# A change to a kernel

A Trainium2 kernel in raw Bass. Each change is traced through the code before it is run; then its result is given, and at the end why.

## The inputs

From the reference program:

~~~python
D_MODEL = 1024
BATCH = 1
SEQ = 512
DEPTH = 2
N_MIXERS = 2
SB_HEADS = 16
SB_HEAD_DIM = D_MODEL // SB_HEADS
Q_BLOCK = 128
HG_EXPAND = 128
HG_HEADS = D_MODEL // HG_EXPAND
HG_KEY_DIM = HG_EXPAND
HG_VAL_DIM = D_MODEL // HG_HEADS
HG_CHUNK = 64
D_FF = 4 * D_MODEL
N_SB = (DEPTH + N_MIXERS - 1) // N_MIXERS
N_HG = DEPTH // N_MIXERS
EPS = 1e-6
CHUNK = 64
CONV_K = 4
GLA_HEADS = 4
GLA_DK = 64
GLA_DV = 128
GLA_QK = GLA_HEADS * GLA_DK
GLA_WIDTH = GLA_HEADS * GLA_DV
GLA_GATE_RANK = 16
GLA_GATE_TEMP = 16.0
DIFF_HEADS = 4
DIFF_DH = 64
DIFF_DV = 2 * DIFF_DH
DIFF_QK = DIFF_HEADS * 2 * DIFF_DH
DIFF_WIDTH = DIFF_HEADS * DIFF_DV
MIX_WIDTH = GLA_WIDTH + DIFF_WIDTH
GLA_CONV_WIDTH = 2 * GLA_QK + GLA_WIDTH
SPLIT_SIZES = (GLA_QK, GLA_QK, GLA_WIDTH, GLA_GATE_RANK, GLA_WIDTH,
               DIFF_QK, DIFF_QK, DIFF_WIDTH, DIFF_WIDTH)
IN_WIDTH = 2 * GLA_QK + 2 * GLA_WIDTH + GLA_GATE_RANK + 2 * DIFF_QK + 2 * DIFF_WIDTH
_drawn_inputs = setup_inputs
def setup_inputs(seed=0):
    out = dict(first_inputs(seed))
    for name, value in second_inputs(seed + 1).items():
        if name != "x":
            out[name + "_2"] = value
    return out
def setup_inputs(seed=0):
    import zlib
    import numpy as np
    out = dict(_drawn_inputs(seed))
    spreads = {}
    factors = {'norm_gains': 2.988,
     'sb_q_gain': 8.0,
     'sb_k_gain': 8.0,
     'hg_norm_gain': 8.0,
     'b_ada_2': 3.701,
     'norm_g_2': 8.0,
     'w_gk_2': 3.286,
     'b_gk_2': 8.0,
     'gla_norm_g_2': 8.0,
     'qn_g_2': 8.0,
     'kn_g_2': 8.0,
     'lam_q1_2': 8.0,
     'lam_k1_2': 8.0,
     'lam_q2_2': 6.952,
     'lam_k2_2': 8.0,
     'diff_norm_g_2': 8.0}
    for name, (base, spread) in spreads.items():
        noise = np.random.default_rng([zlib.crc32(name.encode()), seed]).standard_normal(out[name].shape)
        drawn = base * np.exp(spread * noise) if base else spread * noise
        out[name] = __import__('jax').numpy.asarray(drawn.astype(out[name].dtype))
    for name, factor in factors.items():
        out[name] = (out[name] * factor).astype(out[name].dtype)
    return out
~~~

## The kernel

This version passes the check below. Parts that the changes do not touch are left out, as marked.

~~~python
import math
from contextlib import ExitStack
import numpy as np
import concourse.bass as bass
from concourse import mybir
P = 128
SEQ = 512
D_MODEL = 1024
KT = D_MODEL // P
ST = SEQ // P
D_FF = 4 * D_MODEL
FH = D_FF // 2 // P
# ... lines 13 to 16 left out
DH = 64
PAIRS = D_MODEL // P
HG_HEADS = D_MODEL // P
CHUNK = 64
NCH = SEQ // CHUNK
DIFF_HEADS = 4
# ... lines 23 to 32 left out
SILU = "silu_and_others"
# ... lines 34 to 36 left out
T_HG = T_MLP0 + 2 * (FH + 2 * KT)
# ... lines 38 to 50 left out
M_ONES, M_HEADS, M_ID, M_KEEP = range(4)
N_MATS = M_KEEP + ST
# ... lines 53 to 55 left out
SLOT = {3: 0, 1: 1, 2: 2, 0: 3}
HALF = SEQ // 2
# ... lines 58 to 70 left out
class At:
    def __init__(self, rep, j=None, body=0):
        if isinstance(j, int):
            rep, j = rep + j * body, None
        self.rep, self.j, self.body = rep, j, body
    def __add__(self, k):
        return At(self.rep + k, self.j, self.body)
    def of(self, mul, add=0):
        v = self.rep * mul + add
        return v if self.j is None else self.j * (self.body * mul) + v
    @property
    def v(self):
        return self.of(1)
    def map(self, mul, add=0):
        return At(self.rep * mul + add, self.j, self.body * mul)
def build_program(nc, stream, ada_w, x_in, vecs_in, mats_in, lvmask_in, wgk_in, y_out):
    with ExitStack() as ctx:
        def sb(name, shape, dt):
            return ctx.enter_context(nc.sbuf_tensor(name, shape, dt))
        def psum(name, shape):
            return ctx.enter_context(nc.psum_tensor(name, shape, F32))
        def sem(name):
            return ctx.enter_context(nc.semaphore(name))
        x = sb("x", [P, KT, SEQ], F32)
        h_hi = sb("h_hi", [P, KT, SEQ], F32R)
        h_lo = sb("h_lo", [P, KT, SEQ], F32R)
        raw = sb("raw", [P, RAW, KT, P], F32)
        w_hi = sb("w_hi", [P, 2, KT, P], F32R)
        w_lo = sb("w_lo", [P, 2, KT, P], F32R)
        a_hi0 = sb("a_hi0", [P, KT, SEQ], F32R)
        a_lo0 = sb("a_lo0", [P, KT, SEQ], F32R)
        vecs = sb("vecs", [P, NVEC], F32)
        mats = sb("mats", [P, N_MATS, P], F32)
        lvmask = sb("lvmask", [P, N_MASKS, P], I32)
        mod = sb("mod", [P, 2, MOD_TILES], F32)
        small = sb("small", [P, 32], F32)
        sml = sb("sml", [P, 64], F32)
        acc = sb("acc", [P, SEQ], F32)
        wgk = sb("wgk", [GATE_RANK, 2, 2 * P], F32)
# ... lines 110 to 115 stand in the diff
        def a_lo(k):
            return a_lo0[:, k] if k < KT else a_lo1[:, k - KT]
        ps_g = [psum(f"ps_g{i}", [P, SEQ]) for i in range(2)]
        ps_zt = ctx.enter_context(nc.psum_tensor("ps_zt", [P, 4, SEQ], F32))
        ps_z, ps_t = [ps_zt[:, i] for i in range(3)], ps_zt[:, 3]
# ... lines 121 to 126 stand in the diff
        whi_ready = sem("whi_ready")
        wlo_ready = sem("wlo_ready")
        tile_used = sem("tile_used")
        x_ready = sem("x_ready")
        xsq_ready = sem("xsq_ready")
        acc_ready = sem("acc_ready")
        acc_zero = sem("acc_zero")
        nstat_ready = sem("nstat_ready")
        nln_done = sem("nln_done")
        nrstd_ready = sem("nrstd_ready")
        h_tmp = sem("h_tmp")
        scaled = sem("scaled")
        hhi_ready = sem("hhi_ready")
        h_ready = sem("h_ready")
        matr_ready = sem("matr_ready")
        csil_out, csil_dram = sem("csil_out"), nc.dram_tensor("csil_dram", (1, D_MODEL), F32, kind="Internal").ap()
        y_done = sem("y_done")
        csil_act, csil_dve, lam_dot, lam_ready = sem("csil_act"), sem("csil_dve"), sem("lam_dot"), sem("lam_ready")
        s = {}
        def ev(name):
            if name not in s:
                s[name] = sem(name)
# ... lines 149 to 161 left out
        def split_hi(act, t):
            act.wait_ge(raw_in[raw_slot(t)], raw_count(t))
            if t.rep >= 2:
                act.wait_ge(tile_used, t.of(1, -1))
            nc.scalar.activation(w_hi[:, t.rep % 2], raw[:, raw_slot(t)], ACT.Copy).then_inc(whi_ready, 1)
        def split_lo(pool, t):
            pool.wait_ge(whi_ready, t.of(1, 1))
            pool.wait_ge(wlo_ready, t.v)
            for i in range(0, KT, 2):
                ks = slice(i, i + 2)
# ... lines 172 to 179 left out
        def gemm(pe, t, o, rhs, kts, first, last, waits=None, free=None, used=None, banks=None):
# ... lines 181 to 184 left out
            for n, (k, kk) in enumerate(kts):
                if waits is not None:
                    waits(pe, k, 0)
                nc.tensor.matmul(bank[:], w_hi[:, t.rep % 2, kk], rhs(k)[0], start=(first and n == 0), stop=False)
# ... lines 189 to 204 left out
        def absolute(dst, src):
            return nc.vector.tensor_scalar(dst.bitcast(I32), src.bitcast(I32), 0x7FFFFFFF, None, ALU.bitwise_and)
# ... lines 207 to 214 left out
        def early_hi(act, n, k, gain):
            if n == 2:
                for dst, src in zip(permuted(h_hi[:, k]), natural(x[:, k])):
                    ins = act.activation(dst, src, ACT.Copy, scale=gain(k))
# ... lines 219 to 221 left out
        def early_lo(dve, n, k, gain):
            dve.wait_ge(hhi_ready, KT * n + k + 1)
            hi, lo = h_buf(n)
            if n == 2:
                for dst, src, high in zip(permuted(lo[:, k]), natural(x[:, k]), permuted(hi[:, k].bitcast(F32))):
                    ins = nc.vector.scalar_tensor_tensor(dst, src, gain(k), high, ALU.mult, ALU.subtract)
# ... lines 228 to 231 left out
        def rstd_act(act, n, power=-0.5):
            act.wait_ge(nstat_ready, n + 1)
            halves = zip(permuted(rstd_x), natural(ps_s[:])) if n == 2 else [(rstd_x, ps_s[:])]
            for dst, src in halves:
                ins = act.activation(dst, src, ACT.Ln, bias=small[:, 0:1], scale=1.0 / D_MODEL)
# ... lines 237 to 245 left out
        def norm_pe(pe, n):
# ... lines 247 to 250 left out
            nc.tensor.matmul(ps_s[:], mats[:, M_ONES], acc[:], start=True, stop=True).then_inc(nstat_ready, 1)
# ... lines 252 to 268 left out
        def resid_dve(dve, t, d, r, q, gate=None, squares=True, down=False, nxt=None):
            dve.wait_ge(tile_used, t.of(1, 1))
            xd, bank = x[:, d.v], down_banks[d.rep % 2] if down else ps_g[t.rep % 2][:]
            if down:
# ... lines 273 to 275 left out
                nc.vector.tensor_tensor(xd, tmp_x[0], xd, ALU.add).then_inc(x_ready, 1)
            elif gate is None:
                nc.vector.tensor_tensor(xd, bank, xd, ALU.add).then_inc(x_ready, 1)
            else:
                nc.vector.scalar_tensor_tensor(xd, bank, gate(d), xd, ALU.mult, ALU.add).then_inc(x_ready, 1)
# ... lines 281 to 284 left out
        def sum_dve(dve, q):
            dve.wait_ge(xsq_ready, q.of(1, 1))
            dve.wait_ge(acc_ready, q.v)
            nc.vector.tensor_tensor(acc[:], acc[:], xsq[q.rep % 2], ALU.add).then_inc(acc_ready, 1)
# ... lines 289 to 305 left out
        class Unit:
            def __init__(self, name, mat, width, sq, rstd):
                self.mat, self.width, self.sq, self.rstd = mat, width, sq, rstd
                self.sq_ready, self.stat_ready = sem(name + "_sq_ready"), sem(name + "_stat_ready")
                self.ln_done, self.rstd_ready = sem(name + "_ln_done"), sem(name + "_rstd_ready")
            def act_square(self, act, n, src):
                if n.rep:
                    act.wait_ge(self.stat_ready, n.v)
                act.activation(self.sq, src, ACT.Square).then_inc(self.sq_ready, 1)
# ... lines 315 to 328 left out
        class Turn:
            def __init__(self, name, bank):
                self.bank = bank
                self.src_ready, self.turned, self.done = (sem(name + "_src_ready"), sem(name + "_turned"),
                                                          sem(name + "_done"))
# ... lines 334 to 343 left out
            def dve(self, dve, n, dst):
                dve.wait_ge(self.turned, n.of(1, 1))
                nc.vector.tensor_copy(dst, self.bank[:]).then_inc(self.done, 1)
        class LogSig:
            def __init__(self, name, buf):
                self.buf = buf
                self.abs_ready, self.exp_done = sem(name + "_abs_ready"), sem(name + "_exp_done")
                self.ln_ready, self.ready = sem(name + "_ln_ready"), sem(name + "_ready")
            def dve_abs(self, dve, n, src):
                if n.rep:
                    dve.wait_ge(self.ready, n.v)
                absolute(self.buf, src).then_inc(self.abs_ready, 1)
# ... lines 356 to 379 left out
        def unit(a, j, add=0):
# ... lines 381 to 400 left out
        def att_pv(pe, b):
            pe.wait_ge(wt_second, b.of(ST, ST))
            pe.wait_ge(wt_first, b.of(ST, ST))
# ... lines 404 to 448 left out
        def att_abs_act(act, a, j):
            w = P * (j + 1)
            act.wait_ge(z_ready, unit(a, j, 1))
            if a.rep:
                act.wait_ge(wt_turned, unit(a, j, 1 - ST))
# ... lines 454 to 507 left out
        def att_unit_dve(dve, a, j):
# ... lines 509 to 511 left out
            nc.vector.scalar_tensor_tensor(e[:, :, 0:w], z, 0.0, e[:, :, 0:w], ALU.max,
                                           ALU.add).then_inc(sp_ready, 1)
            dve.wait_ge(sp_ready, unit(a, j, 1))
            keep = mats[:, M_KEEP:M_KEEP + ST].rearrange("p i t -> p (i t)")[:, SEQ - w:SEQ]
            for h in range(2):
                back = e[:, h, 0:w][:, ::-1]
                nc.vector.tensor_tensor_scan(back, keep[:, ::-1], back, FAR, ALU.mult, ALU.add).then_inc(sum_ready, 1)
            dve.wait_ge(sum_ready, a.of(2 * ST, 2 * Z_ORDER.index(j) + 2))
# ... lines 520 to 529 left out
        def att_u_dve(dve, g, i, dst):
# ... lines 531 to 533 left out
            if g.rep >= 2 and i < 2:
                dve.wait_ge(z_ready, g.of(ST, -ST))
# ... lines 536 to 539 left out
        def att_qk_dve(dve, g, k, dst, gain):
            dve.wait_ge(att_unit.rstd_ready, g.of(2, k + 1))
            dve.wait_ge(au_ready, g.of(3, k + 1))
            nc.vector.scalar_tensor_tensor(dst, dst, gain, rstd_b, ALU.mult, ALU.mult).then_inc(qk_ready, 1)
# ... lines 544 to 585 left out
        def out_act(act, T, R, Q, squares=True, last=False, nxt=None):
# ... lines 587 to 592 left out
        def out_pool(pool, T, last=False):
            for d in range(KT - 2 if last else KT - 1):
                split_lo(pool, At(T + d + 2))
        def out_dve(dve, T, R, Q, gate=None, squares=True, nxt=None, low=False):
# ... lines 597 to 604 left out
        ada_in = [sem(f"ada_in{i}") for i in range(ADA)]
# ... lines 606 to 626 left out
        def modulation_dve(dve, m, i, col):
# ... lines 628 to 632 left out
            nc.vector.tensor_reduce(col, ada_b[slot].rearrange("p k f -> p (k f)"), AX.X, ALU.add).then_inc(ada_part, 1)
# ... lines 634 to 654 left out
        def ffn_act(act, m, T, n, R, Q, nxt=None):
# ... lines 656 to 658 left out
            for half in range(2):
                for quarter in (2 * half, 2 * half + 1):
                    dst = a_hi0 if quarter % 2 == 0 else a_hi1
                    for j in quarter_loop(act, m, quarter):
                        for k in range(4):
# ... lines 664 to 678 left out
                            act.activation(dst[:, At(k, j, 4).v], r_b[k % 2], ACT.Square).then_inc(ahi_ready, 1)
# ... lines 680 to 702 left out
        def ffn_dve(dve, m, T, n, R, Q, nxt=None):
# ... lines 704 to 733 left out
            nc.vector.tensor_tensor(mod[:, m], mod[:, m], vecs[:, VC[f"b_ada{m}"]:VC[f"b_ada{m}"] + MOD_TILES],
                                    ALU.add).then_inc(mod_ready, 1)
# ... lines 736 to 752 left out
        kk, bb, hv, qq, sg = ([scr[:, 2 * i + k] for k in range(2)] for i in range(5))
        ls_b, lf_b, u1_b, hsq_b, hrstd_b, u0_b = (scr[:, 10 + i] for i in range(6))
# ... lines 755 to 764 left out
        hkf_ready, hk_ready, hb_ready, hc_ready = ev("hkf_ready"), ev("hk_ready"), ev("hb_ready"), ev("hc_ready")
# ... lines 766 to 777 left out
        def hg_level_pe(pe, a, n):
# ... lines 779 to 793 left out
            for i in range(2 if n else ST):
                ts = slice(P * i, P * i + P)
# ... lines 796 to 811 left out
        def hg_pv_pe(pe, a):
# ... lines 813 to 816 left out
            for i in range(ST):
                for j in range(i, ST):
                    ti, tj = (slice(P * SLOT[t], P * SLOT[t] + P) for t in (i, j))
                    s = sd_b[:, ti] if i == j else si_b[:, P * INTER[i, j]:P * INTER[i, j] + P]
                    ins = nc.tensor.matmul(ps_o[:, tj], hv[a.rep % 2][:, ti], s,
                                           start=(i == j == 0), stop=(i == j == ST - 1), skip_group_check=True)
# ... lines 823 to 857 left out
        def hg_e_act(act, a, l):
            if l == 7:
# ... lines 860 to 862 left out
                act.activation(kl_b[:, P:SEQ], d_b[1][:, P:SEQ], ACT.Exp, scale=-1.0).then_inc(hkp_ready, 1)
                act.activation(eb_b, bb[a.rep % 2], ACT.Exp).then_inc(heb_ready, 1)
# ... lines 865 to 868 left out
            act.activation(e2_b[l % 2], d[:, 0:HALF], ACT.Exp).then_inc(he_ready, 1)
            act.wait_ge(hdk_ready, exp_n(a, l))
            act.wait_ge(hlev_ready, a.of(NL, l if l >= 2 else 0))
            act.activation(kp_b[l % 2], d[:, HALF:SEQ], ACT.Exp, scale=-1.0).then_inc(hkp_ready, 1)
# ... lines 873 to 878 left out
        def hg_last_act(act, g, part):
            par = g.rep % 2
            if part == 0:
# ... lines 882 to 884 left out
                act.activation(kk[par], kf_b, ACT.Exp).then_inc(hk_ready, 1)
            else:
                dst, done = (qq[par], hqe_ready) if part == 2 else (sg[par], hsg_ready)
                act.wait_ge(h_ls.ready, g.of(3, part))
                act.activation(dst, dst, ACT.Exp).then_inc(done, 1)
        def hg_act(act, g, a, b):
            t = g.map(4, T_HG) if g else None
            if g: split_hi(act, t + 1)
            elif a: split_hi(act, At(T_HG_O + 1))
# ... lines 894 to 901 left out
            if g: split_hi(act, t + 2)
# ... lines 903 to 911 left out
            if g: split_hi(act, t + 3)
# ... lines 913 to 915 left out
            if g: split_hi(act, t + 4)
# ... lines 917 to 919 left out
            if a:
                act.wait_ge(hinter_ready, a.of(2, 1))
                act.wait_ge(hpv_ready, a.v)
                act.activation(si_b[:, 0:SEQ], ps_z[2][:], ACT.Copy).then_inc(hsi_ready, 1)
                act.wait_ge(hinter_ready, a.of(2, 2))
                act.activation(si_b[:, SEQ:SEQ + 2 * P], ps_z[0][:, 0:2 * P], ACT.Copy).then_inc(hsi_ready, 1)
        def hg_front_dve(dve, g, part, stage=0):
            t, par = g.map(4, T_HG), g.rep % 2
# ... lines 928 to 944 left out
            if part == 1:
                if g.rep >= 2:
                    dve.wait_ge(hpv_ready, g.of(1, -1))
                h_turn.dve(dve, g, hv[par])
# ... lines 949 to 955 stand in the diff
                nc.vector.tensor_tensor(kf_b, lf_b, bank, ALU.subtract).then_inc(hkf_ready, 1)
# ... lines 957 to 971 stand in the diff
                    dve.wait_ge(hqr_ready, g.of(4, -4))
                    dve.wait_ge(hlev_ready, g.of(NL, -NL))
                h_ls.dve_min(dve, n, bank, qq[par])
            else:
                h_ls.dve_min(dve, n, bank, sg[par])
# ... lines 977 to 980 left out
        def hg_qk_dve(dve, a, l):
            par = a.rep % 2
            if l == 7:
                dve.wait_ge(heb_ready, a.of(1, 1))
                dve.wait_ge(hinter_ready, a.of(2))
                end1, end2 = (eb_b[:, c:c + 1] for c in (P * SLOT[1], P * SLOT[2] + P - 1))
                k0, k1 = (kl_b[:, P * SLOT[i]:P * SLOT[i] + P] for i in range(2))
                nc.vector.tensor_tensor(qr_b[:, 0:SEQ - P], qq[par][:, 0:SEQ - P], eb_b[:, 0:SEQ - P],
# ... lines 989 to 1000 left out
            nc.vector.tensor_tensor(packed(qp_b[l % 2], w), queries(qq[par], w), packed(e2_b[l % 2], w),
                                    ALU.mult).then_inc(hqk_ready, 1)
        def hg_sel_dve(dve, a, n):
# ... lines 1004 to 1014 left out
            else:
                mask = lvmask[:, N_MASKS - 1].unsqueeze(1).to_broadcast([P, ST, P])
                nc.vector.copy_predicated(blocks(sd_b, P), mask, blocks(ps_z[0], P)).then_inc(hsel_done, 1)
        def hg_dve(dve, g, a, b):
# ... lines 1019 to 1032 left out
            if b:
# ... lines 1034 to 1039 left out
                for dst, *src in zip(natural(on_b), *(permuted(v) for v in (ot_b, sg[b.rep % 2]))):
                    ins = nc.vector.tensor_tensor(dst, *src, ALU.mult)
# ... lines 1042 to 1069 left out
        def hg_d_pool(pool, a, l):
            b, c, d = bb[a.rep % 2], cc[a.rep % 2], d_b[l % 2]
            pool.wait_ge(hc_ready, a.of(1, 1))
            pool.wait_ge(hkp_ready, exp_n(a, PREV_HG[l]) if l >= 2 else a.of(8))
            if l == 7:
                first, rest = slice(P * SLOT[1], P * SLOT[1] + P), slice(HALF, SEQ)
                nc.gpsimd.tensor_tensor(d[:, first], c[:, first], b[:, P * SLOT[1]:P * SLOT[1] + 1].to_broadcast([P, P]),
                                        ALU.subtract)
                nc.gpsimd.tensor_tensor(blocks(d[:, rest], P), blocks(c[:, rest], P),
                                        b[:, HALF + P - 1:SEQ:P].unsqueeze(2).to_broadcast([P, 2, P]),
# ... lines 1080 to 1082 left out
            nc.gpsimd.tensor_tensor(packed(d[:, 0:HALF], w), queries(b, w), between(b, w, "odd"),
                                    ALU.subtract).then_inc(hd_ready, 1)
            nc.gpsimd.tensor_tensor(packed(d[:, HALF:SEQ], w), keys(c, w), between(b, w, "even"),
# ... lines 1086 to 1089 left out
        ITEMS = [("gla", 0)] + [("diff", h) for h in range(DIFF_HEADS)] + [("gla", 1)]
        FIRST_TILE = {("gla", 0): 3, ("gla", 1): 7 + 4 * DIFF_HEADS} | {("diff", h): 7 + 4 * h for h in range(DIFF_HEADS)}
        R_TILE = 2
        OWN = {"gla": {}, "diff": {1: [("evac", 0)], 2: [("stat", "q")], 3: [("evac", 1)], 4: [("stat", "k")],
                                   5: [("evac", 2)], 6: [("turn", "v")], 8: [("silu", 3)]}}
        for _c in range(4):
            OWN["gla"].setdefault(2 * _c + 1, []).append(("taps", _c))
            OWN["gla"][2 * _c + 3] = [("silu", _c)]
        OWN["gla0"] = {i: list(OWN["gla"][i]) for i in OWN["gla"]}
        OWN["gla0"][3].remove(("silu", 0))
        OWN["gla0"].setdefault(6, []).append(("silu", 4))
        OWN["gla0"][7].append(("silu", 5))
        OWN["gla1"] = {2 * c + 1: [("taps", c)] for c in range(4)}
        OWN["gla1"][5][:0] = [("functions", SILU), ("silu", 0), ("silu", 1), ("functions", EXP_LN)]
# ... lines 1104 to 1111 stand in the diff
        BACK = {"gla": {0: [("turn", 0)], 1: [("turn", "k"), ("functions", EXP_LN)], 2: [("turn", 1)], 4: [("update",)],
                        6: [("read",), ("square", 0)], 7: [("stat", 0), ("square", 1)], 8: [("olo", 0)], 9: [("stat", 1)],
                        10: [("olo", 1)]},
                "diff": {0: [("scores", 0)], 1: [("scores", 1)], 2: [("attn", 0), ("scores", 2)],
                         4: [("attn", 1), ("scores", 3)], 5: [("attn", 2)], 7: [("attn", 3)],
                         8: [("pv",), ("square", "o")], 9: [("stat", "o")], 10: [("olo", "o")]}}
        G1 = ITEMS[-1]
        DRAIN = [("split",), ("out", 0, 0, 6), ("read", G1), ("square", 0, G1), ("out", 1, 0, 2), ("stat", 0, G1),
                 ("square", 1, G1), ("out", 1, 2, 6), ("olo", 0, G1), ("stat", 1, G1), ("out", 0, 6, 7), ("out", 1, 6, 7),
                 ("olo", 1, G1)]
        def schedule():
            steps = [("start",), ("gate_in",)]
            left = {}
            before = None
# ... lines 1126 to 1140 stand in the diff
                    for i in back:
                        for s in back[i]:
# ... lines 1143 to 1148 stand in the diff
                    steps += due[half]
                left = {i - n: due[i] for i in range(n, 16) if due[i]}
                if it is None:
                    steps += DRAIN
# ... lines 1153 to 1157 left out
        SWISH = [s[1:] for s in STEPS if s[0] == "silu"]
        SILUS = [s for s in STEPS if s[0] == "gate"]
# ... lines 1160 to 1163 left out
        def item_n(it, l, per=1):
            return (l * (GLA_PAIRS if it[0] == "gla" else DIFF_HEADS) + it[1]) * per
        def parity(it):
            return ITEMS.index(it) % 2
        res = [[scr[:, 6 * i + k] for k in range(6)] for i in range(2)]
        cv_b, bls_b, gx_b, glr_b = [scr[:, 12], scr[:, 13]], scr[:, 14], scr[:, 15], scr[:, 16]
        gb_b = [scr2[:, 0], scr2[:, 1]]
        gx_b, gls_b = [gx_b, res[1][4]], [bls_b, res[1][5]]
# ... lines 1172 to 1184 left out
        glr_ready, gate_ready, gx_ready, gb_ready = ev("glr_ready"), ev("gate_ready"), ev("gx_ready"), ev("gb_ready")
# ... lines 1186 to 1198 left out
        def reader(tile, l):
            if tile < R_TILE:
                return z_out, 2 * l + tile + 1
            if tile == R_TILE:
                return glr_ready, l + 1
            it = max((i for i in ITEMS if FIRST_TILE[i] <= tile), key=lambda i: FIRST_TILE[i])
# ... lines 1205 to 1212 left out
        def stat_src(name, it, l):
# ... lines 1214 to 1216 left out
            return (ps_z[2] if name == 1 else ps_o), M_ONES, P
        def conv_tile(c, it):
            return {0: it[1], 1: 2 + it[1], 2: 4 + 2 * it[1], 3: 5 + 2 * it[1]}[c]
        def silu_src(c, it, l):
            if it == ITEMS[0] and c >= 4:
# ... lines 1222 to 1233 left out
        def start_pe(pe, l):
            T, n = T_B2 + l * B2_TILES, 5 + 2 * l
            first = b2_rhs(n - 1)
            shift_pe(pe, l, 0)
            gemm(pe, At(T), T, first, H1, True, False, h_waits(n - 1), (x_ready, 7 * KT - 1) if l else None)
            norm_pe(pe, 4 + l)
            gemm(pe, At(T), T, first, H2, False, True, h_waits(n - 1))
            shift_pe(pe, l, 1)
            gemm(pe, At(T + 1), T + 1, first, ALL, True, True, None, (x_ready, 7 * KT) if l else None)
# ... lines 1243 to 1259 left out
        def b2_pe(pe, l):
            T = T_B2 + l * B2_TILES
            for s in STEPS:
# ... lines 1263 to 1269 left out
                elif s[0] == "gate":
# ... lines 1271 to 1281 left out
                elif s[0] == "stat":
# ... lines 1283 to 1286 left out
                    nc.tensor.matmul(ps_s[:], mats[:, stat_src(s[1], it, l)[1]], bsq_b, start=True,
                                     stop=True).then_inc(b_unit.stat_ready, 1)
                elif s[0] == "turn":
                    src = {"k": res[parity(it)][1], 0: res[parity(it)][2], 1: res[parity(it)][3], "v": bvT_b}[s[1]]
# ... lines 1291 to 1299 left out
                    for i in range(ST):
                        ts = slice(P * i, P * i + P)
                        ins = nc.tensor.transpose(ps_t[:, ts], src[:, ts], mats[:, M_ID])
                    ins.then_inc(b_turn.turned, 1)
                elif s[0] == "update":
                    pe.wait_ge(b_turn.done, max(nth(TURNS, (t, it), l).v for t in ("k", 0, 1)) + 1)
                    for c in range(NCH):
                        r = slice(CHUNK * (c % 2), CHUNK * (c % 2) + CHUNK)
# ... lines 1308 to 1314 left out
                elif s[0] == "read":
                    n = item_n(it, l)
                    pe.wait_ge(gs_ready, (n + 1) * NCH)
# ... lines 1318 to 1320 left out
                    for c in range(NCH):
                        cs = slice(CHUNK * c, CHUNK * c + CHUNK)
                        for m in range(2):
                            r = slice(DH * m, DH * m + DH)
                            ins = nc.tensor.matmul((ps_o if m == 0 else ps_z[2])[:, cs], st_b[r, P * c:P * c + P],
                                                   res[parity(it)][0][r, cs], start=True, stop=True)
                            if c == NCH - 1:
                                ins.then_inc(go_ready, 1)
                elif s[0] == "scores":
                    j, w = s[1], P * (s[1] + 1)
                    pe.wait_ge(bstd_used, nth(STATS, ("k", it), l).v + 1)
                    n = item_n(it, l) * ST
                    pe.wait_ge(dexp_ready, (n + j) * 2)
                    for m in range(2):
                        r = slice(DH * m, DH * m + DH)
                        nc.tensor.matmul(ps_z[m][:, 0:w], res[parity(it)][0][r, P * j:P * j + P],
                                         res[parity(it)][1][r, 0:w], start=True, stop=True).then_inc(ds_ready, 1)
                elif s[0] == "attn":
                    j, n = s[1], item_n(it, l) * ST + s[1]
                    pe.wait_ge(dattn_ready, n + 1)
                    pe.wait_ge(dat_ready, n)
                    for i in range(j + 1):
                        ts = slice(P * i, P * i + P)
                        ins = nc.tensor.transpose(ps_z[2][:, ts], p_b[j % 2][0][:, ts], mats[:, M_ID])
                    ins.then_inc(dturned, 1)
                elif s[0] == "pv":
                    pe.wait_ge(dat_ready, (item_n(it, l) + 1) * ST)
                    pe.wait_ge(bog_ready, out_n(it, 0, l))
                    for i in range(ST):
                        ins = nc.tensor.matmul(ps_o[:, P * i:SEQ], res[parity(it)][2][:, P * i:P * i + P],
                                               at_b[:, i, P * i:SEQ], start=(i == 0), stop=(i == ST - 1))
                    ins.then_inc(dpv_ready, 1)
        def b2_act(act, l):
            T = T_B2 + l * B2_TILES
            for s in STEPS:
                it = s[-1]
                if s[0] == "start":
                    rstd_act(act, 4 + l)
                    for k in range(KT):
                        norm_hi(act, l, k)
                        if k == 1:
                            split_hi(act, At(T + R_TILE))
                        elif k == 3:
                            act.wait_ge(ws_done, 2 * l + 2)
                            act.activation(ws_b, ps_o[:, 0:2], ACT.Copy).then_inc(ws_ready, 2)
                        elif k == 5:
# ... lines 1367 to 1373 stand in the diff
                elif s[0] == "split":
                    split_hi(act, At(T + B2_TILES - KT + 1))
                elif s[0] == "gate":
# ... lines 1377 to 1383 stand in the diff
                    act.activation(gls_b[p], gx_b[p], ACT.Abs).then_inc(b_ls.abs_ready, 1)
                    act.wait_ge(b_ls.abs_ready, n + 1)
                    act.activation(gls_b[p], gls_b[p], ACT.Exp, scale=-1.0).then_inc(b_ls.exp_done, 1)
                    act.wait_ge(b_ls.exp_done, n + 1)
                    act.activation(gls_b[p], gls_b[p], ACT.Ln, bias=1.0).then_inc(b_ls.ln_ready, 1)
                elif s[0] == "functions":
                    act.preload_act_table_set(s[1])
                elif s[0] == "silu":
# ... lines 1392 to 1395 left out
                    elif it == ITEMS[0]:
# ... lines 1397 to 1401 left out
                    if it[0] == "diff":
                        act.preload_act_table_set(SILU)
                    act.activation(res[parity(it)][c], silu_src(c, it, l), ACT.Silu, bias=shift).then_inc(bres_ready, 1)
                    if it[0] == "diff":
                        act.preload_act_table_set(EXP_LN)
                elif s[0] == "taps":
                    c = s[1]
                    act.wait_ge(tile_used, T + FIRST_TILE[it] + c + 1)
                    if c >= 2:
                        act.wait_ge(bres_ready, swish_n(c - 2, it, l))
                    elif it[1]:
# ... lines 1413 to 1418 stand in the diff
                    bank = ps_g[(T + tile) % 2][:]
                    if s[1] < 2:
                        b_unit.act_square(act, nth(STATS, ("qk"[s[1]], it), l), bank)
                    else:
# ... lines 1423 to 1426 left out
                elif s[0] == "square":
                    n = nth(STATS, s[1:], l)
                    src, mat, width = stat_src(s[1], it, l)
                    if s[1] in (0, 1):
                        act.wait_ge(go_ready, item_n(it, l, 2) + s[1] + 1)
                        b_unit.act_square(act, n, src[:])
                    elif s[1] == "o":
                        act.wait_ge(dpv_ready, item_n(it, l) + 1)
                        b_unit.act_square(act, n, src[:])
# ... lines 1436 to 1443 left out
                elif s[0] == "decay":
                    act.wait_ge(gdec_ready, item_n(it, l) + 1)
                    act.activation(dec_b[it[1]], dec_b[it[1]], ACT.Exp, scale=-1.0 / 16).then_inc(gdec_exp, 1)
                    act.wait_ge(gs_ready, item_n(it, l) * NCH)
                    act.activation(sml[:, 0:NCH], gb_b[it[1]][:, CHUNK - 1:SEQ:CHUNK], ACT.Exp,
                                   scale=1.0 / 16).then_inc(gdec_end, 1)
                elif s[0] == "scores":
                    j, w = s[1], P * (s[1] + 1)
                    for m in range(2):
                        n = (item_n(it, l) * ST + j) * 2 + m
# ... lines 1454 to 1460 left out
        def b2_dve(dve, l):
            T = T_B2 + l * B2_TILES
            for s in STEPS:
# ... lines 1464 to 1479 left out
                    dve.wait_ge(acc_zero, 6 + l)
                elif s[0] == "gate2":
                    p, n = s[1], nth(SILUS, ("gate", s[1]), l)
                    dve.wait_ge(b_ls.ln_ready, n.v + 1)
# ... lines 1484 to 1493 stand in the diff
                    dve.wait_ge(cv_first, (l * GLA_PAIRS + it[1]) * 4 + c + 1)
                    done = (l * GLA_PAIRS + it[1]) * 12 + 3 * c
                    for tap in range(1, 4):
                        if tap > 1:
                            dve.wait_ge(cv_done, done + tap - 1)
                        nc.vector.scalar_tensor_tensor(src[:, tap:SEQ], bank[:, 0:SEQ - tap],
                                                       vec(f"conv{l}", (3 - tap) * KT + conv_tile(c, it)),
                                                       src[:, tap:SEQ], ALU.mult, ALU.add).then_inc(cv_done, 1)
                elif s[0] == "stat":
                    n = nth(STATS, s[1:], l).v
                    src = stat_src(s[1], it, l)[0]
                    dve.wait_ge(b_unit.rstd_ready, n + 1)
                    if s[1] in ("q", "k"):
                        gain = vec(f"qn{l}") if s[1] == "q" else small[:, 3 + l:4 + l]
                        nc.vector.scalar_tensor_tensor(res[parity(it)]["qk".index(s[1])], src[:], gain, brstd_b,
# ... lines 1509 to 1514 left out
                    nc.vector.scalar_tensor_tensor(bot_b, src[:], gain, brstd_b, ALU.mult,
# ... lines 1516 to 1525 left out
                elif s[0] == "turn":
                    dst = res[parity(it)][2] if s[1] == "v" else ktok_b[it[1]] if s[1] == "k" else vtok_b[it[1]][s[1]]
                    b_turn.dve(dve, nth(TURNS, s[1:], l), dst)
                elif s[0] == "decay2":
# ... lines 1530 to 1534 left out
                elif s[0] == "update":
# ... lines 1536 to 1539 left out
                    for c in range(NCH):
# ... lines 1541 to 1543 left out
                        else:
                            dve.wait_ge(gs_ready, n * NCH + c)
                            nc.vector.scalar_tensor_tensor(st_b[:, P * c:P * c + P], st_b[:, P * (c - 1):P * c],
                                                           sml[:, c:c + 1], u, ALU.mult, ALU.add).then_inc(gs_ready, 1)
                elif s[0] == "scores":
                    j, w = s[1], P * (s[1] + 1)
                    for m in range(2):
                        n = (item_n(it, l) * ST + j) * 2 + m
# ... lines 1552 to 1554 left out
                        nc.vector.memset(z[0:CHUNK, w - CHUNK:w], NEG).then_inc(dmask_ready, 1)
# ... lines 1556 to 1560 left out
                elif s[0] == "soft":
                    j, w, n = s[1], P * (s[1] + 1), item_n(it, l) * ST + s[1]
# ... lines 1563 to 1574 left out
                    nc.vector.scalar_tensor_tensor(p0, p1, r1, p0, ALU.mult, ALU.add).then_inc(dattn_ready, 1)
                elif s[0] == "attn":
                    j, n = s[1], item_n(it, l) * ST + s[1]
# ... lines 1578 to 1582 left out
        def b2_pool(pool, l):
            T = T_B2 + l * B2_TILES
            for s in STEPS:
                if s[0] == "start":
# ... lines 1587 to 1589 left out
                    split_lo(pool, At(T + R_TILE + 1))
                    split_lo(pool, At(T + R_TILE + 2))
                elif s[0] == "gemm" and s[2] == 0:
                    split_lo(pool, At(T + s[1] + 1))
                elif s[0] == "split":
# ... lines 1595 to 1601 stand in the diff
                                            g[:, :, CHUNK - 1:CHUNK].to_broadcast([P, NCH, CHUNK]),
                                            ALU.subtract).then_inc(gdec_ready, 1)
        block = ctx.enter_context(nc.Block())
        GAIN = [lambda d, name=name: vecs[:, bass.ds(d + VC[name], 1)] if not isinstance(d, int) else vec(name, d)
                for name in ("ng00", "ng01", "ng10", "ng11")]
# ... lines 1607 to 1609 left out
        def _(sp):
# ... lines 1611 to 1616 left out
            sp.dma_start(mats[:], mats_in.rearrange("p (m f) -> p m f", f=P)).then_inc(mats_in_sem, 16)
# ... lines 1618 to 1653 left out
        def _(act):
            act.preload_act_table_set(EXP_LN)
            prologue_act(act)
            split_hi(act, At(0))
# ... lines 1658 to 1669 left out
            for l in range(2):
                split_hi(act, At(T_B2 + l * B2_TILES + 1))
                b2_act(act, l)
                out_act(act, T_B2 + l * B2_TILES + B2_TILES - KT, (6 + l) * KT, (5 + l) * KT, l == 0, l == 1,
                        None if l else (6, GAIN[5]))
# ... lines 1675 to 1680 stand in the diff
            c = vecs[:, VC["c"]:VC["c"] + KT]
            absolute(small[:, 16:24], c).then_inc(matr_ready, 1)
            for l in range(2):
                lam0 = LAM_INIT[l]
# ... lines 1685 to 1700 left out
            for l in range(2):
                nc.vector.tensor_scalar(sml[:, 60:61], sml[:, 56 + 2 * l:57 + 2 * l], LAM_INIT[l], None,
                                        ALU.add).then_inc(lam_ready, 1)
# ... lines 1704 to 1733 left out
def lay_out(np, a):
# ... lines 1735 to 1737 left out
    def ffn(w1, w2):
        out = []
        for half in range(2):
            out.append(tiles(w1, [half * FH * P + P * i for i in range(FH)]))
            rows = w2[half * FH * P:(half + 1) * FH * P]
            up, down = tiles(rows[:D_MODEL], [P * d for d in range(KT)]), tiles(rows[D_MODEL:], [P * d for d in range(KT)])
            out.append(np.stack([up, down], 1).reshape(2 * KT, P, KT * P))
# ... lines 1745 to 1750 left out
    for l in range(2):
        stream.append(tiles(a["w_in_2"][l], B2_COLUMNS))
        stream.append(tiles(a["w_out_2"][l], full))
# ... lines 1754 to 1771 left out
    keep = [P * i + c != SEQ - P - 1 + r for i in range(ST)]
    mats = np.stack([r == r + 0 * c, r // DH == c // DH, r == c] + keep,
# ... lines 1774 to 1778 left out
    parts = [stream, ada, a["x"][0].T.reshape(KT, P, SEQ), vecs, mats, lvmask, wgk]
    return {n: np.ascontiguousarray(v) for n, v in zip(names, parts)}
def kernel(**inputs):
# ... lines 1782 to 1790 left out
    y = nc.dram_tensor("y", (KT, P, SEQ), F32, kind="ExternalOutput").ap()
# ... lines 1792 to 1794 left out
    return _np.ascontiguousarray(_np.reshape(got, (D_MODEL, SEQ)).T)[None]
~~~

## The check

Each version is built for the chip and then run in the instruction-level simulator with its race detector on. The run must end, and the outputs must be finite and agree with the reference within bounds. A version can fail by a data race, a semaphore race, a deadlock, NaN or inf, wrong values, a read of memory that it has not written, or a refusal by the build. The simulator fills memory that was never written with NaN and refuses most reads of bytes that still belong to an earlier tile.

## Change 1, to the kernel above

~~~diff
--- before.py
+++ after.py
@@ -110,6 +110,8 @@
         scr = sb("scr", [P, 17, SEQ], F32)
         with nc.sbuf_tensor("a_hi1", [P, KT, SEQ], F32R) as a_hi1, nc.sbuf_tensor("a_lo1", [P, KT, SEQ], F32R) as a_lo1:
             pass
+        reset = sb("reset", [P, HALF], F32)
+        reset_c = sb("reset_c", [P, SEQ], F32)
         scr2 = sb("scr2", [P, 16, SEQ], F32)
         def a_hi(k):
             return a_hi0[:, k] if k < KT else a_hi1[:, k - KT]
@@ -121,6 +123,8 @@
         down_banks = ps_z[0:2]
         ps_o = psum("ps_o", [P, SEQ])
         ps_s = psum("ps_s", [P, SEQ])
+        reset_ready = sem("reset_ready")
+        reset_c_ready = sem("reset_c_ready")
         vecs_in_sem, mats_in_sem, late_in = sem("vecs_in_sem"), sem("mats_in_sem"), sem("late_in")
         x_in_sem = [sem(f"x_in{k}") for k in range(KT)]
         raw_in = [sem(f"raw_in{i}") for i in range(RAW)]
@@ -949,7 +953,7 @@
                 return
             if part == 0:
                 if g.rep:
-                    dve.wait_ge(hb_ready, g.of(4))
+                    dve.wait_ge(hb_ready, g.of(2))
                 dve.wait_ge(hu_ready, g.of(4, 1))
                 h_ls.dve_min(dve, n, bank, lf_b)
                 dve.wait_ge(h_ls.ready, n.of(1, 1))
@@ -957,15 +961,13 @@
                 if g.rep >= 2:
                     dve.wait_ge(heb_ready, g.of(1, -1))
                     dve.wait_ge(hdk_ready, g.of(8, -8))
-                for i in range(ST):
-                    ts = slice(P * SLOT[i], P * SLOT[i] + P)
-                    dst, src = bb[par][:, ts], lf_b[:, ts]
-                    if i % 2:
-                        dst, src = dst[:, ::-1], src[:, ::-1]
-                    nc.vector.tensor_tensor_scan(dst, mats[:, M_ONES], src, 0.0, ALU.mult,
-                                                 ALU.add).then_inc(hb_ready, 1)
+                dve.wait_ge(reset_ready, 2)
+                nc.vector.tensor_tensor_scan(bb[par][:, HALF:SEQ], reset[:], lf_b[:, HALF:SEQ], 0.0, ALU.mult,
+                                             ALU.add).then_inc(hb_ready, 1)
+                nc.vector.tensor_tensor_scan(bb[par][:, 0:HALF][:, ::-1], reset[:], lf_b[:, 0:HALF][:, ::-1], 0.0,
+                                             ALU.mult, ALU.add).then_inc(hb_ready, 1)
                 dve.wait_ge(hkf_ready, g.of(1, 1))
-                dve.wait_ge(hb_ready, g.of(4, 4))
+                dve.wait_ge(hb_ready, g.of(2, 2))
                 nc.vector.tensor_tensor(cc[par], bb[par], kf_b, ALU.subtract).then_inc(hc_ready, 1)
             elif part == 2:
                 if g.rep >= 2:
@@ -1104,8 +1106,7 @@
         OWN["gla1"][8] = [("functions", SILU), ("silu", 2), ("silu", 3), ("functions", EXP_LN)]
         OWN["gla1"][10] = [("functions", SILU), ("silu", 4)]
         OWN["gla1"][11] = [("silu", 5), ("functions", EXP_LN)]
-        for _i, _s in ((2, "decay"), (6, "decay2")):
-            OWN["gla1"].setdefault(_i, []).append((_s,))
+        OWN["gla1"].setdefault(6, []).append(("decay2",))
         for _i, _t in ((7, "k"), (9, 0), (10, 1)):
             OWN["gla1"].setdefault(_i, []).append(("turn", _t))
         OWN["gla1"][11].append(("update",))
@@ -1126,15 +1127,18 @@
             for it in ITEMS + [None]:
                 first = it == ITEMS[0]
                 n = 0 if it is None else (12 if it == G1 else 8)
-                due = [list(left.get(i, [])) for i in range(16)]
-                if it:
-                    own = OWN["gla0" if first else "gla1" if it == G1 else "diff"]
+                due = [[s for s in left.get(i, []) if s[0] != "silu" or s[-1][0] != "diff"] for i in range(16)]
+                gate = [s for i in left for s in left[i] if s[0] == "silu" and s[-1][0] == "diff"]
+                if it and it != G1:
+                    own = OWN["gla0" if first else "diff"]
                     for i in own:
                         due[i] += [s + (it,) for s in own[i]]
+                    if it == ITEMS[2]:
+                        due[3].append(("decay", G1))
                     if first:
                         due[1] += [("gate", p) for p in range(GLA_PAIRS)]
                         due[2] += [("gate2", 0), ("gate2", 1)]
-                        due[3] += [("decay", it), ("functions", SILU, it), ("silu", 0, it)]
+                        due[4][:0] = [("decay", it), ("functions", SILU, it), ("silu", 0, it)]
                         due[7].append(("decay2", it))
                 if before and it:
                     back = BACK[before[0]]
@@ -1143,6 +1147,10 @@
                             due[i].append(s + (before,))
                             if s[0] == "scores":
                                 due[i].append(("soft", s[1], before))
+                due[0] += gate
+                if it == G1:
+                    for i in OWN["gla1"]:
+                        due[i] += [s + (it,) for s in OWN["gla1"][i]]
                 for half in range(n):
                     if not first or half >= 2:
                         steps.append(("gemm", FIRST_TILE[it] + half // 2, half % 2))
@@ -1367,7 +1375,8 @@
                             split_hi(act, At(T + R_TILE + 1))
                     split_hi(act, At(T + R_TILE + 2))
                 elif s[0] == "gemm" and s[2] == 0:
-                    split_hi(act, At(T + s[1] + 1))
+                    if s[1] != R_TILE + 2:
+                        split_hi(act, At(T + s[1] + 1))
                 elif s[0] == "gate_in":
                     act.wait_ge(tile_used, T + R_TILE + 1)
                     act.activation(glr_b[0:GATE_RANK], ps_g[(T + R_TILE) % 2][0:GATE_RANK], ACT.Copy).then_inc(glr_ready, 1)
@@ -1377,7 +1386,7 @@
                     p = s[1]
                     act.wait_ge(gate_ready, l * 2 + p + 1)
                     n = nth(SILUS, s, l).v
-                    act.wait_ge(gb_ready, l * 2 * NCH)
+                    act.wait_ge(gb_ready, l * 2)
                     act.activation(gx_b[p], ps_z[p][:], ACT.Identity, bias=vec(f"b_gk{l}", p)).then_inc(gx_ready, 1)
                     act.wait_ge(gx_ready, l * 2 + p + 1)
                     act.wait_ge(b_ls.ready, n - p)
@@ -1413,6 +1422,8 @@
                         act.wait_ge(bres_ready, swish_n(c + 2, ITEMS[0], l))
                     act.activation(cv_b[c % 2], ps_g[(T + FIRST_TILE[it] + c) % 2][:], ACT.Copy,
                                    scale=vec(f"conv{l}", 3 * KT + conv_tile(c, it))).then_inc(cv_first, 1)
+                    if c == 0 and it == ITEMS[0]:
+                        split_hi(act, At(T + R_TILE + 3))
                 elif s[0] == "evac" and it[0] == "diff" and s[1] < 3:
                     tile = FIRST_TILE[it] + s[1]
                     act.wait_ge(tile_used, T + tile + 1)
@@ -1484,10 +1495,8 @@
                     nc.vector.scalar_tensor_tensor(gx_b[p], gx_b[p], 0.0, gls_b[p], ALU.min,
                                                    ALU.subtract).then_inc(b_ls.ready, 1)
                     dve.wait_ge(b_ls.ready, n.v + 1)
-                    for c in range(NCH):
-                        cs = slice(CHUNK * c, CHUNK * c + CHUNK)
-                        nc.vector.tensor_tensor_scan(gb_b[p][:, cs], mats[:, M_ONES, 0:CHUNK], gx_b[p][:, cs], 0.0,
-                                                     ALU.mult, ALU.add).then_inc(gb_ready, 1)
+                    dve.wait_ge(reset_c_ready, 2)
+                    nc.vector.tensor_tensor_scan(gb_b[p], reset_c[:], gx_b[p], 0.0, ALU.mult, ALU.add).then_inc(gb_ready, 1)
                 elif s[0] == "taps":
                     c, bank = s[1], ps_g[(T + FIRST_TILE[it] + s[1]) % 2]
                     src = silu_src(c, it, l)
@@ -1595,7 +1604,7 @@
                     split_lo(pool, At(T + B2_TILES - KT + 1))
                 elif s[0] == "decay":
                     it = s[-1]
-                    pool.wait_ge(gb_ready, (l * 2 + it[1] + 1) * NCH)
+                    pool.wait_ge(gb_ready, l * 2 + it[1] + 1)
                     pool.wait_ge(gk_ready, item_n(it, l))
                     g = blocks(gb_b[it[1]], CHUNK)
                     nc.gpsimd.tensor_tensor(blocks(dec_b[it[1]], CHUNK), g,
@@ -1675,6 +1684,12 @@
         @block.vector
         def _(dve):
             nc.vector.memset(acc[:], 0.0).then_inc(acc_zero, 1)
+            nc.vector.memset(reset[:], 1.0).then_inc(reset_ready, 1)
+            dve.wait_ge(reset_ready, 1)
+            nc.vector.memset(reset[:, 0:HALF:P], 0.0).then_inc(reset_ready, 1)
+            nc.vector.memset(reset_c[:], 1.0).then_inc(reset_c_ready, 1)
+            dve.wait_ge(reset_c_ready, 1)
+            nc.vector.memset(reset_c[:, 0:SEQ:CHUNK], 0.0).then_inc(reset_c_ready, 1)
             nc.vector.memset(small[:, 0:1], EPS).then_inc(matr_ready, 1)
             dve.wait_ge(vecs_in_sem, 16)
             nc.vector.tensor_scalar(small[:, 1:2], vec("kg"), float(DH) ** -0.5, None, ALU.mult).then_inc(matr_ready, 1)
~~~

### Trace

1. The diff in order.
- Allocation: `reset` [P,256] F32 (1024 B per partition) and `reset_c` [P,512] F32 (2048 B) go between the closed `with` of `a_hi1`/`a_lo1` and `scr2`.
- Semaphores `reset_ready` and `reset_c_ready` are added.
- `hg_front_dve` part 0: four scans become two over `HALF`, and the `hb_ready` counts drop from 4 to 2 per group.
- `OWN["gla1"]`: "decay" leaves index 2. `schedule` moves decay for G1 into `ITEMS[2]`, delays the first decay/silu to slot 4, and regroups diff silus.
- `b2_act`: `split_hi` of tile T+5 moves from the gemm of tile 4 to the first item's taps 0.
- `gb_ready`: 8 per gate becomes 1, in act, dve and pool.
- The DVE prologue gains four memsets.

2. Scan geometry. `SLOT = {3: 0, 1: 1, 2: 2, 0: 3}`. Columns 256:512 hold blocks 2 and 0, which were scanned forward (i even). Columns 0:256 hold blocks 3 and 1, which were scanned reversed. The zeros from `reset[:, 0:HALF:P]` lie at 0 and 128. Forward, they restart at columns 256 and 384. Reversed, they restart at 255 and 127. Each matches the old block starts, since 0*state + src equals a scan from 0.0. The geometry is right if `reset` holds ones and zeros.

3. `hb_ready` counts. Group 0 gives 2, and `g.of(2, 2)` is 2. Group 1 enters with `g.of(2)` = 2 and ends at 4. Group 7 enters at 14 and ends at 16. The printed waits agree. Any `hb_ready` wait in omitted lines is not judged.

4. `gb_ready` counts. Each of two gates per layer adds 1. Layer 0 pool waits are 1 and 2; layer 1 waits are 3 and 4, and the act wait is `l * 2` = 2. The increments come in gate order p=0, p=1 on the DVE. The counts close.

5. `reset_c` pattern: zeros at every 64th of 512 columns, so eight restarts as before. The shape [P,512] matches `gx_b[p]` and `gb_b[p]`.

6. Prologue memsets. The first writes 1.0 and raises the semaphore to 1, the DVE waits for 1, and the strided memset raises it to 2. Both are fp32 SBUF writes. The reader waits for 2. The initial write-after-write is ordered by the wait.

7. Moved split. The tile is T+5. `split_hi` waits `tile_used` at t-1 = T+4. Taps 0 of the first item has already waited `T + FIRST_TILE[it] + c + 1` = T+4. It is due at index 1, and the gemm entries of the first item begin at half 2 with tile 4, whose own split (tile 5) is now skipped. Tile 5 is split once, before tile 6. No missing split and no deadlock is visible.

8. Decay for G1. It moves to the third item, while gates 0 and 1 run in the first. `pool.wait_ge(gb_ready, l * 2 + it[1] + 1)` covers the scan. `dec_b` placement is left out, so nothing is concluded about its overlap.

9. Who owns the bytes of `reset`? The code enters `with nc.sbuf_tensor("a_hi1", ...) as a_hi1, nc.sbuf_tensor("a_lo1", ...) as a_lo1:` with body `pass`, so both are released at once. The handles are still used later by `a_hi(k)` and `ffn_act`. This is a deliberate overlay: `a_hi1` is 8*512*4 = 16384 B and `a_lo1` another 16384, together 32768. `scr2` is 16*512*4 = 32768. Before the change `scr2` took exactly the released range.

10. After the change the next allocations after release are `reset` and `reset_c`. With the released base called B, `reset` is B..B+1024, `reset_c` is B+1024..B+3072, and `scr2` begins at B+3072. `a_hi1` remains B..B+16384. So `reset` is the same memory as `a_hi1[:, 0, 0:256]`; `reset_c` covers `a_hi1[:, 0, 256:512]` and `a_hi1[:, 1, 0:256]`. The net growth is 3 KiB; a space total cannot be formed because `RAW`, `NVEC` and `N_MASKS` are omitted.

11. Is `a_hi1` written between the memsets and the first scan? In `ffn_act`, `dst = a_hi0 if quarter % 2 == 0 else a_hi1`, and quarters 1 and 3 run `act.activation(dst[:, At(k, j, 4).v], r_b[k % 2], ACT.Square)`. With j=0, k=0 this writes `a_hi1[:, 0]`, all 512 columns, and k=1 writes `a_hi1[:, 1]`. `T_HG = T_MLP0 + 2 * (FH + 2 * KT)` puts the whole first FFN ahead of the HG groups in the tile stream. The memsets stand once, at the start of the vector block, and no printed line repeats them. The constants are therefore gone before the first HG scan, and `reset_c` before layer 0 of B2, on every schedule.

12. Could it be reported as a race instead? `reset_ready` is 2 long before, so that wait gives no protection. But the DVE executes its queue as strict FIFO, and its HG work follows the FFN residuals, each behind `tile_used`, which PE raises after consuming the `a_hi1` tiles. That orders ACT's squares before the scans. The early memsets precede DVE work on which the FFN's input depends. So the accesses look ordered, with stale contents. The bytes were written, so the uninitialised-NaN fill does not apply; raw allocations printed here already reuse bytes under two names.

13. What does the scan compute? The state is factor*state + lf, where the factor is now a squared FFN activation (the last quarter, tile 0), nonnegative and unbounded, often 0. The log gate `lf` is negative. Where the factors run above 1 for several tokens, the state multiplies: five factors near 5 with lf near -0.7 take a state of -0.7 to about -2700. The sum is no longer monotone, so b at a query minus b at a boundary can be strongly positive.

14. Effect downstream: `hg_d_pool` forms these differences, then `act.activation(e2_b[l % 2], d[:, 0:HALF], ACT.Exp)` and `act.activation(kp_b[l % 2], d[:, HALF:SEQ], ACT.Exp, scale=-1.0)`. An fp32 exp overflows above about 88.7. The Trainium skill's ScalarE page gives +Inf in as +Inf out and no clamp that keeps a large exp finite. With `norm_gains` scaled by 2.988, FFN activations of a few units are likely, and 128 partitions by 512 columns by eight groups give many runs. Infinity, then inf*0 or inf-inf in the matmuls, is likely. If the activations were small, the result would be finite and wrong.

15. Weighing. The counts, geometry and schedule moves close on printed lines. The overlay in steps 10 and 11 is certain on every schedule: the reset masks are overwritten by the first FFN. The forecast is failure in the HG scans, with overflow in the exponentials as the likelier first sign and finite wrong values as the close alternative.

Verdict before the run: it produces NaN or inf (chance of passing: 4 in 100).

### Result

The version read memory that it had not written, or went out of bounds.

~~~text
RuntimeError: Attempt to read data for sbuf tensor reset (id: 25) accessed memory that's potentially conflicting with
  - a_hi1 (line 111, 
~~~

## Trying a fix

Steps 9 to 11 found this fault: the message's `reset` (id 25) took bytes that `a_hi1` from line 111 still uses through its handle. `reset_c` shares the slip. Both need bytes outside the overlay, hence allocation before the `with`, which also restores `scr2` to the released base.

~~~diff
--- before.py
+++ after.py
@@ -109,8 +109,8 @@
         wgk = sb("wgk", [GATE_RANK, 2, 2 * P], F32)
         scr = sb("scr", [P, 17, SEQ], F32)
+        reset = sb("reset", [P, HALF], F32)
+        reset_c = sb("reset_c", [P, SEQ], F32)
         with nc.sbuf_tensor("a_hi1", [P, KT, SEQ], F32R) as a_hi1, nc.sbuf_tensor("a_lo1", [P, KT, SEQ], F32R) as a_lo1:
             pass
-        reset = sb("reset", [P, HALF], F32)
-        reset_c = sb("reset_c", [P, SEQ], F32)
         scr2 = sb("scr2", [P, 16, SEQ], F32)
         def a_hi(k):
~~~

`reset` and `reset_c` now stay live while `a_hi1` and `a_lo1` are placed, so the FFN squares cannot reach them. `scr2`, 32768 bytes, again covers exactly the released pair. The final top stays 3072 bytes above the old kernel's, as in the version that built. The remaining risk is a fault hidden behind the first scan: the earlier `("decay", G1)`, where `dec_b` is left out, or the moved `split_hi`. Their printed counts close, so a pass is likely. Chance of passing: 88 in 100.

The patched version passed the check.

The pass bears out the placement cause and shows that the 3072 added bytes fit below the overlay; the patched version was not run on a chip. The patch cures the fault, adds no wait and gives up no part of the change. `reset` and `reset_c` moved together, so the run does not prove that `reset_c` alone would have failed. The earlier `("decay", G1)` and the moved `split_hi` also passed.

## Why change 1 failed

A name that outlives its `with` keeps its address, but the allocator no longer reserves the bytes for it, and the check refuses most reads of bytes that still belong to another tensor. Before the change the scan factors came from `mats`, allocated outside the released range. The printed writes of `gb_b`, which is in `scr2`, are made anew in `gate2`.

A chip would be harmed: by the code, the scan would multiply by squared activations where it needs ones and zeros (not run).

The trace in hindsight. The forecast was wrong in kind, though its cause was right: it expected infinities, and the run stopped earlier at a refused read. Steps 9 to 11 decided the cause.

Step 15 is false in "overflow in the exponentials as the likelier first sign": the scan that reads `reset` comes before those exponentials and was refused. Step 12 set aside the NaN fill and noted that two names already share bytes, but did not weigh the second rule, the refusal of bytes held by another tile.

Steps 13 and 14 guessed activation sizes without a run. The failing result settles the overlap of `reset`; that of `reset_c` rests on the allocation order in step 10. Step 8 rightly left `dec_b` open, since its placement is left out.

To carry over. When a change allocates a buffer after a scope that closes while its handles stay in use, work out which released bytes it takes, and whether one name writes them between a write through the other name and a later read of what that wrote. The simulator refuses most such reads before any bad arithmetic can follow from them.
